# A change to a kernel

A Trainium2 kernel in raw Bass. Each change is traced through the code before it is run; then its result is given, and at the end why.

## The inputs

From the reference program:

~~~python
D_MODEL = 1024
BATCH = 1
SEQ = 512
DEPTH = 2
MEM_LEN = 256
EPS = 1e-6
ATTN_HEADS = 4
ATTN_HEAD_DIM = 64
ATTN_WIDTH = ATTN_HEADS * ATTN_HEAD_DIM
DILATED_PATTERNS = ((128, 1), (512, 4), (2048, 16))
WINDOW_BLOCK = 128
ROPE_THETA = 500000.0
ROPE_DIM = ATTN_HEAD_DIM // 4
CONV_GROUPS = 4
CONV_WIDTH = D_MODEL // 4
CONV_K = 3
GDN_HEADS = 4
GDN_HEAD_DIM = 128
GDN_WIDTH = GDN_HEADS * GDN_HEAD_DIM
GDN_CONV_K = 4
GDN_CHUNK = 64
MIX_WIDTH = ATTN_WIDTH + CONV_WIDTH + GDN_WIDTH
IN_SPLITS = (ATTN_WIDTH, ATTN_WIDTH, ATTN_WIDTH,
             CONV_WIDTH, CONV_WIDTH, CONV_WIDTH,
             GDN_WIDTH, GDN_WIDTH, GDN_WIDTH, GDN_HEADS, GDN_HEADS, GDN_WIDTH)
IN_WIDTH = 3 * ATTN_WIDTH + 3 * CONV_WIDTH + 4 * GDN_WIDTH + 2 * GDN_HEADS
XATTN_HEADS = 4
XATTN_HEAD_DIM = D_MODEL // XATTN_HEADS
XATTN_WIDTH = XATTN_HEADS * XATTN_HEAD_DIM
FFN_HIDDEN = -(-8 * D_MODEL // (3 * 256)) * 256
GRID_W = 64
CTX_LEN = 256
HEAD_DIM = 64
ROPE_THETA_2 = 10000.0
def setup_inputs(seed=0):
    out = dict(first_inputs(seed))
    for name, value in second_inputs(seed + 1).items():
        if name != "x":
            out[name + "_2"] = value
    return out
def setup_inputs(seed=0):
    import zlib
    import numpy as np
    out = dict(_drawn_inputs(seed))
    spreads = {}
    factors = {'gdn_norm': 3.819,
     'norm_xattn_pre': 2.991,
     'norm_xattn_post': 2.98,
     'norm_ffn_pre': 2.729,
     'norm_ffn_post': 3.915,
     'ctx_2': 8.0,
     'c_ctx_2': 3.63,
     'mod_b_2': 8.0,
     'norm_g_2': 8.0,
     'a_q_gain_2': 8.0,
     'a_k_gain_2': 8.0,
     'b_sink_2': 8.0,
     'c_dw_b_2': 60.599,
     'c_ln_g_2': 32.172,
     'c_ln_b_2': 64.0,
     'd_rpb_2': 169.419}
    for name, (base, spread) in spreads.items():
        noise = np.random.default_rng([zlib.crc32(name.encode()), seed]).standard_normal(out[name].shape)
        drawn = base * np.exp(spread * noise) if base else spread * noise
        out[name] = __import__('jax').numpy.asarray(drawn.astype(out[name].dtype))
    for name, factor in factors.items():
        out[name] = (out[name] * factor).astype(out[name].dtype)
    return out
~~~

## The kernel

This version passes the check below. Parts that the changes do not touch are left out, as marked.

~~~python
from contextlib import ExitStack
import numpy as np
import concourse.bass as bass
from concourse import mybir
P = 128
D = 1024
KC = D // P
S = 512
TT = S // P
M = 256
MT = M // P
DEPTH = 2
# ... lines 13 to 23 left out
CC = 4
# ... lines 25 to 219 left out
class Book:
# ... lines 221 to 228 left out
    def done(self, name, *key, by=1):
        self.count[name] = self.count.get(name, 0) + by
        self.mark((name, *key), name, self.count[name])
        return self.sem(name), by
    def loaded(self, name, *key):
        return self.done(name, *key, by=16)
    def when(self, *event):
        name, value = self.known.marks[event] if self.known else ("start", 1)
        if name == "bank_free":
            n, use = self.known.jobs[value]
            name, value = f"bank_free{n}", use + 1
        return self.sem(name), value
# ... lines 241 to 245 left out
        assert key not in self.jobs, key
# ... lines 247 to 255 left out
    def filled(self, *key):
        return self.done("bank_filled", *key)
    def bank(self, eng, banks, *key):
        eng.wait_ge(*self.when("bank_filled", *key))
        return banks[self.known.jobs[key][0] if self.known else 0]
    def freed(self, *key, also=None):
        n = self.known.jobs[key][0] if self.known else 0
        if also:
            self.mark(also, "bank_free", key)
        return self.sem(f"bank_free{n}"), 1
    def tile_used(self, *key):
        self.tiles += 1
        if key:
            self.mark(("bank_filled", *key), "w_used", self.tiles)
        return self.sem("w_used"), 1
def build(nc, dram, out, book, stop=None):
    f32, f32r, i32 = mybir.dt.float32, mybir.dt.float32r, mybir.dt.int32
    ALU, ACT, AX = mybir.AluOpType, mybir.ActivationFunctionType, mybir.AxisListType
    done, loaded, when = book.done, book.loaded, book.when
    pc, cc = param_columns(), const_columns()
    ctx = ExitStack()
    sems = {}
    def sem(name):
        if name not in sems:
            sems[name] = ctx.enter_context(nc.semaphore(name))
        return sems[name]
    book.sem = sem
    def sb(stack, name, shape, dt=f32):
        return stack.enter_context(nc.sbuf_tensor(name, shape, dt))
    with ctx:
        hT = sb(ctx, "hT", [P, KC, S])
        w_raw = sb(ctx, "w_raw", [P, RAW, KC * P])
        w_hi = sb(ctx, "w_hi", [P, SPLIT, KC * P], f32r)
        w_lo = sb(ctx, "w_lo", [P, SPLIT, KC * P], f32r)
        par = sb(ctx, "par", [P, pc.n])
        con = sb(ctx, "con", [P, cc.n])
        rope_t = sb(ctx, "rope_t", [P, 2, S])
        rstd = sb(ctx, "rstd", [P, S])
        mod = sb(ctx, "mod", [P, DEPTH, 3 * KC, 2])
        mod_sum = sb(ctx, "mod_sum", [P, 2, P])
        mod_gain = sb(ctx, "mod_gain", [P, 2, KC])
        cond = sb(ctx, "cond", [P, KC, 2])
        col = sb(ctx, "col", [P, 256])
# ... lines 299 to 306 left out
            mod_raw = sb(a1, "mod_raw", [P, 2, KC * P])
        with ExitStack() as a2:
            x_inv = sb(a2, "x_inv", [P, TT, S])
            xt_inv = sb(a2, "xt_inv", [P, TT, S])
            at_mat = sb(a2, "at_mat", [P, TT, S])
            rel_t = sb(a2, "rel_t", [P, TT, S])
# ... lines 313 to 320 stand in the diff
        top = ExitStack()
        ctx.enter_context(top)
        sb(top, "region_a", [P, KC * (S + M) * 2 + KC * M])
        with ExitStack() as u1:
            g_qkv = sb(u1, "g_qkv", [P, 12, S])
            g_gate = sb(u1, "g_gate", [P, GH, S])
            with ExitStack() as u1a:
                a_qk = sb(u1a, "a_qk", [P, 4, S])
# ... lines 329 to 335 stand in the diff
                acc = sb(u1a, "acc", [P, 2, S])
                pos = sb(u1a, "pos", [P, S], i32)
                ab = sb(u1a, "ab", [8, S])
            with ExitStack() as u1b:
                attn_t = sb(u1b, "attn_t", [P, TT, S])
                k_dec = sb(u1b, "k_dec", [P, TT, S])
# ... lines 342 to 348 left out
        with ExitStack() as u2:
            xq = sb(u2, "xq", [P, KC, S])
            xk = sb(u2, "xk", [P, KC, M])
            xv = sb(u2, "xv", [P, KC, M])
            y_x = sb(u2, "y_x", [P, KC, S])
            m_in = sb(u2, "m_in", [P, KC, M])
# ... lines 355 to 361 stand in the diff
            f_lo = sb(u3, "f_lo", [P, FC, S], f32r)
        with ExitStack() as u4:
            cT = sb(u4, "cT", [P, KC, M])
            with ExitStack() as u5:
                e_q = sb(u5, "e_q", [P, 2 * CC, S + M])
                e_kd = sb(u5, "e_kd", [P, 4, S + M])
                e_vt = sb(u5, "e_vt", [P, 6, 2 * P])
# ... lines 369 to 376 stand in the diff
                d_k = sb(u6, "d_k", [P, CC, S + M])
                d_vt = sb(u6, "d_vt", [P, 6, 4 * P])
                d_q = sb(u6, "d_q", [P, CC, S])
                d_g = sb(u6, "d_g", [P, CC, S])
                c_g = sb(u6, "c_g", [P, CC, S])
                c_u = sb(u6, "c_u", [P, CC, S + CT - 1])
                c_y = sb(u6, "c_y", [P, CC, S])
                d_v = sb(u6, "d_v", [P, CC, S + M])
        banks = [ctx.enter_context(nc.psum_tensor(f"bank{i}", [P, 512], f32)) for i in range(BANKS)]
# ... lines 386 to 392 left out
        ones, ident = C("ones"), C("ident")
        filled, freed = book.filled, book.freed
        def claim(pe, *key, hold=False):
            return book.claim(pe, banks, *key, hold=hold)
        def bank(eng, *key):
            return book.bank(eng, banks, *key)
# ... lines 399 to 431 left out
        def product(pe, *args, **options):
            for _ in product_steps(pe, *args, **options):
                pass
        def product_steps(pe, key, inputs, kc=KC, width=P, need=None):
            outs = [claim(pe, name, *key, hold=True) for name, _, _, _ in inputs]
            for k in range(kc):
                t, b = divmod(blocks[0], KC)
                if b == 0:
                    pe.wait_ge(sem("w_split"), t + 1)
                if need:
                    for event in need(k):
                        pe.wait_ge(*when(*event))
                wh = w_hi[:, t % SPLIT, b * P:b * P + width]
                wl = w_lo[:, t % SPLIT, b * P:b * P + width]
                for i, (name, hi, lo, n) in enumerate(inputs):
                    o = outs[i][:width, :n]
                    pe.matmul(o, wh, hi[:, k, :n], start=k == 0, stop=False)
                    pe.matmul(o, wh, lo[:, k, :n], start=False, stop=False)
                    mm = pe.matmul(o, wl, hi[:, k, :n], start=False, stop=k == kc - 1)
                    last = i == len(inputs) - 1
                    if k == kc - 1 and not last:
                        mm.then_inc(*filled(name, *key))
                if b == KC - 1:
                    mm.then_inc(*book.tile_used(*((name, *key) if k == kc - 1 else ())))
                elif k == kc - 1:
                    mm.then_inc(*filled(name, *key))
                blocks[0] += 1
                if k == kc - 1:
                    for name, _, _, _ in inputs:
                        book.release(name, *key)
                yield
        def pre_norm_act(act, key, gain, src, hi, n, sources, after=(), between=None):
            for c in range(KC):
# ... lines 465 to 468 left out
                act.activation(hi[:, c, :n], src[:, c, :n], ACT.Copy, scale=G(gain, c)).then_inc(*done("hi", *key, c))
# ... lines 470 to 473 left out
        def squares_act(act, key, src, n, wait=None):
# ... lines 475 to 480 left out
        def rms_act(act, key, n, scale=1.0 / D):
            b = bank(act, "ssq", *key)
            act.activation(col[:, 0:n // P], b[:, 0:n // P], ACT.Sqrt, bias=C("eps"), scale=scale)\
               .then_inc(*freed("ssq", *key, also=("rms", *key)))
        def rstd_act(act, key, n):
            b = bank(act, "rstd", *key)
            act.activation(rstd[:, :n], b[:, :n], ACT.Copy).then_inc(*freed("rstd", *key, also=("rstd_in", *key)))
# ... lines 488 to 496 left out
        def spread_dve(dve, key, n):
# ... lines 498 to 501 left out
            for t in range(m):
                op = dve.tensor_scalar(spread[:, P * t:P * t + P], ident, col[:, 4 + t:5 + t], None, ALU.mult)
            op.then_inc(*done("spread", *key))
        def pre_norm_dve(dve, key, gain, src, hi, lo, n):
            for c in range(KC):
                dve.wait_ge(*when("hi", *key, c))
                dve.scalar_tensor_tensor(out=lo[:, c, :n], in0=src[:, c, :n], scalar=G(gain, c),
                                         in1=hi[:, c, :n].bitcast(f32), op0=ALU.mult, op1=ALU.subtract)\
# ... lines 510 to 512 left out
        def post_norm_act(act, key, y):
            for c in range(KC):
                b = bank(act, "y", *key, c)
                act.activation(y[:, c, :], b[:, :], ACT.Copy).then_inc(*freed("y", *key, c, also=("y_in", *key, c)))
# ... lines 517 to 535 left out
        def split_act(act, src, c, key, n=S, hi=None):
            act.activation((a_hi if hi is None else hi)[:, c, :n], src, ACT.Copy).then_inc(*done("hi", *key, c))
        def split_dve(dve, src, c, key, n=S, hi=None, lo=None):
            dve.wait_ge(*when("hi", *key, c))
            dve.tensor_tensor((a_lo if lo is None else lo)[:, c, :n], src,
                              (a_hi if hi is None else hi)[:, c, :n].bitcast(f32), ALU.subtract)\
               .then_inc(*done("lo", *key, c))
        def inputs_ready(key):
            return lambda k: [("hi", *key, k), ("lo", *key, k)]
        def att_scores_pe(pe, key, u, unit):
            for i, (k0, nk, mms, _) in enumerate(unit["parts"]):
                b = claim(pe, "s", *key, u, i)
                for j, (q, k) in enumerate(mms):
                    mm = pe.matmul(b[:, :nk], q, k, start=j == 0, stop=j == len(mms) - 1)
                mm.then_inc(*filled("s", *key, u, i))
        def att_turn_pe(pe, key, u, unit, s):
            pe.wait_ge(*when("p", *key, u))
            c = 0
# ... lines 554 to 560 stand in the diff
            for u in us:
                for i in range(len(units[u]["parts"])):
                    pe.wait_ge(*when("pt_in", *key, u, i))
            head_no = units[us[0]]["head"]
            spans = {}
            for u in us:
                for k0, nk, _, _ in units[u]["parts"]:
                    for kt in range(k0 // P, (k0 + nk) // P):
                        q0 = units[u]["q0"]
                        lo, hi = spans.get(kt, (q0, q0))
                        spans[kt] = (min(lo, q0), max(hi, q0 + P))
            order = sorted(spans, key=lambda kt: spans[kt][0] - spans[kt][1])
            base = units[us[0]]["q0"]
            for o in range(len(vt(0, head_no))):
                b = claim(pe, "o", *key, us[-1], o)
                for n, kt in enumerate(order):
                    lo, hi = spans[kt]
                    v = vt(kt, head_no)[o]
                    mm = pe.matmul(b[:v.shape[-1], lo - base:hi - base], v, pt[:, kt, lo - base:hi - base],
                                   start=n == 0, stop=n == len(order) - 1, skip_group_check=True)
                mm.then_inc(*filled("o", *key, us[-1], o))
        def head_end(units, u):
# ... lines 583 to 609 stand in the diff
                    m = C("zero").broadcast_to([P, nk]) if mask is None else mask
# ... lines 611 to 617 stand in the diff
                    c += nk
                dve.wait_ge(*when("s_in", *key, u, len(parts) - 1))
                if u >= 2:
                    dve.wait_ge(*when("p", *key, u - 2))
                dve.tensor_scalar(att_col(u, 2), att_col(u, len(parts) - 1), -1.0, None, ALU.mult)\
                   .then_inc(*done("max", *key, u))
            def divide(u):
                n = sum(nk for _, nk, _, _ in units[u]["parts"])
                dve.wait_ge(*when("exp", *key, u))
                if units[u].get("sink") is not None:
                    dve.tensor_tensor(att_col(u, 3), att_col(u, 3), att_col(u, 5), ALU.add)\
                       .then_inc(*done("sum_sink", *key, u))
# ... lines 630 to 636 stand in the diff
                    if before:
                        before(u)
# ... lines 639 to 669 stand in the diff
            return 3 * int(name[2]) + {"gq": 0, "gk": 1, "gv": 2}[name[:2]]
        def conv_index(name):
            return int(name[2]) + {"gq": 0, "gk": 4, "gv": 8}[name[:2]]
        def att_units(l):
            units = []
            for h in range(AH):
                lo = AD * (h % 2)
                for t in range(TT):
                    q = a_qk[lo:lo + AD, 2 * (h // 2), P * t:P * t + P]
                    k = a_qk[lo:lo + AD, 2 * (h // 2) + 1, 0:P * (t + 1)]
                    units.append({"head": h, "group": h, "q0": P * t,
                                  "parts": [(0, P * (t + 1), [(q, k)], cmask[:, P * (TT - 1 - t):S])]})
            return units
        def in_product_pe(pe, l):
            for i, (name, _, width) in enumerate(JOBS):
                product(pe, (l,), [(name, a_hi, a_lo, S)], width=width,
                        need=inputs_ready(("mix", l)) if i == 0 else None)
# ... lines 687 to 690 left out
        def in_product_dve(dve, l):
# ... lines 692 to 695 left out
            for name, _, width in JOBS:
# ... lines 697 to 757 left out
        def in_product_act(act, l):
            for i, name in enumerate(GDN):
                act.wait_ge(*when("tap", l, i, GK - 1))
                act.activation(g_qkv[:, g_index(name), :], acc[:, i % 2, :], ACT.Silu).then_inc(*done("silu", l, i))
            for h in range(GH):
                act.wait_ge(*when("gate_in", l, h))
                act.activation(g_gate[:, h, :], g_gate[:, h, :], ACT.Silu).then_inc(*done("gate", l, h))
# ... lines 765 to 797 left out
        def att_take_act(l):
            def take(act, u):
# ... lines 800 to 943 left out
        def gdn_act(act, l):
# ... lines 945 to 952 left out
            act.activation(cols(EX), cols(EX), ACT.Exp, scale=-1.0).then_inc(*done("exp_z", l))
            act.activation(cols(BE).rearrange("p (n h) -> p n h", h=GH),
                           cols(AB, 2 * NH).rearrange("p (n h) -> p n h", h=2 * GH)[:, :, GH:2 * GH],
                           ACT.Exp, scale=-1.0).then_inc(*done("exp_b", l))
# ... lines 957 to 959 left out
            act.activation(cols(EX), cols(EX), ACT.Ln, bias=ones[:, 0:1]).then_inc(*done("ln_z", l))
            act.wait_ge(*when("kd", l))
            act.activation(cols(CD), cols(DC + NH), ACT.Exp).then_inc(*done("chunk_decay", l))
            act.activation(cols(KD), cols(KD), ACT.Exp).then_inc(*done("k_decay", l))
            act.activation(cols(NB), cols(DC), ACT.Exp).then_inc(*done("exp_d", l))
            b = bank(act, "l2", l)
            act.activation(cols(L2), b[:, 0:NH], ACT.Sqrt, bias=C("eps_q"), scale=float(GD)).then_inc(*done("rms_q", l))
            act.activation(cols(L2 + NH), b[:, NH:2 * NH], ACT.Sqrt, bias=C("eps"))\
               .then_inc(*freed("l2", l, also=("rms_k", l)))
            for n in range(TT):
                b = bank(act, "row", l, n, 0)
                act.activation(dec[:, n, :], b[:, :], ACT.Exp).then_inc(*done("dec", l, n))
                act.wait_ge(*when("rel_in", l, n))
                act.activation(rel_t[:, n, :], rel_t[:, n, :], ACT.Exp).then_inc(*done("rel", l, n))
            for n in range(TT):
# ... lines 975 to 984 left out
                op.then_inc(*freed("vt", l, n, also=("vbeta", l, n)))
            for n in range(TT):
                b = bank(act, "x1", l, n)
                act.activation(x_inv[:, n, :], b[:, :], ACT.Copy).then_inc(*freed("x1", l, n, also=("x", l, 0, n)))
            for s in range(1, 7):
                for n in range(TT):
# ... lines 991 to 993 left out
                    act.activation(yv[:, n, :], b[:, :], ACT.Copy).then_inc(*freed("y", l, s, n, also=("y_in", l, s, n)))
            for n in range(TT):
# ... lines 996 to 998 left out
                act.activation(yv[:, 2 + n % 2, :], b[:, :], ACT.Copy).then_inc(*freed("vn", l, n, also=("vn_in", l, n)))
# ... lines 1000 to 1015 left out
        def gdn_dve(dve, l):
# ... lines 1017 to 1049 left out
            def diag(n, w):
                i = 4 * n + w
                if i >= 2:
                    dve.wait_ge(*when("bank_filled", "row", l, (i - 2) // 4, (i - 2) % 4))
# ... lines 1054 to 1079 left out
            for n in range(TT):
# ... lines 1081 to 1099 left out
                dve.tensor_tensor(xt3, over_heads(ident), xt3, ALU.subtract).then_inc(*done("xt", l, 0, n))
            for s in range(1, 7):
                for n in range(TT):
                    if s >= 2:
                        dve.wait_ge(*when("bank_filled", "y", l, s - 1, n))
# ... lines 1105 to 1140 left out
            for n in range(TT):
                if n >= 2:
                    dve.wait_ge(*when("bank_filled", "o_row", l, n - 2))
# ... lines 1144 to 1158 left out
        LAT, CTX = slice(0, S), slice(S, S + M)
        PARTS = (("lat", hT, LAT, S, 0), ("ctx", None, CTX, M, 1))
        EJ = even_jobs()
# ... lines 1162 to 1164 left out
        def mod_gain_dve(dve, i):
            g = par[:, pc[f"norm_g{i}"][0]:pc[f"norm_g{i}"][0] + KC]
            if i:
                dve.wait_ge(*when("shifted_in", 0, "ctx", KC - 1))
# ... lines 1169 to 1173 left out
        def mod_norm_act(act, i, p, n, w, sources):
# ... lines 1175 to 1180 left out
            for c in range(KC):
                act.wait_ge(*when("scaled", i, p, c))
                act.activation(b_hi[:, c, o:o + n], mod_tmp(i)[:, c % 2, :n], ACT.Identity, bias=mod[:, i, c, w:w + 1])\
                   .then_inc(*done("hi", i, p, c))
        def mod_tmp(i):
            return e_t if i == 0 else c_y
        def mod_norm_dve(dve, i, p, n, w):
# ... lines 1188 to 1194 left out
            for c in range(KC + 1):
# ... lines 1196 to 1200 left out
                if c:
                    e = c - 1
                    dve.wait_ge(*when("hi", i, p, e))
# ... lines 1204 to 1209 left out
        def both(name):
            return [(f"{name}/lat", b_hi, b_lo, S), (f"{name}/ctx", b_hi[:, :, S:], b_lo[:, :, S:], M)]
# ... lines 1212 to 1218 left out
        E_GATE = [n for n, _, _ in EJ if n[1] == "g"]
        NORMED = ["ak"] + [f"aq{c}" for c in range(CC)]
        ROPED = ["ak", "bk"] + [f"{x}q{c}" for x in "ab" for c in range(CC)]
# ... lines 1222 to 1231 left out
        def even_prep_pe(pe):
# ... lines 1233 to 1238 left out
            for i, name in enumerate(ROPED):
                pe.wait_ge(*(when("e_normed", name, "lat") if name in NORMED else when("e_in", name, "lat")))
                b = claim(pe, "e_swap", name)
                pe.matmul(b[:, :], C("rope2"), e_place(name)[:, LAT], start=True, stop=True).then_inc(*filled("e_swap", name))
            for j, name in enumerate(("av", "bv")):
                pe.wait_ge(*when("e_in", name, "ctx"))
# ... lines 1245 to 1249 left out
        def even_prep_act(act):
            for i, name in enumerate(NORMED):
                for p, _, sl, n, _ in PARTS:
                    if i >= 2:
                        act.wait_ge(*when("e_normed", NORMED[i - 2], p))
                    act.activation(e_t[:, i % 2, sl], e_place(name)[:, sl], ACT.Square).then_inc(*done("e_sq", name, p))
                for p, _, sl, n, _ in PARTS:
                    b = bank(act, "e_ssq", name, p)
                    act.activation(e_t[:, i % 2, sl], b[:, :n], ACT.Sqrt, bias=C("eps"), scale=1.0 / AD)\
                       .then_inc(*freed("e_ssq", name, p, also=("e_rms", name, p)))
            for j, name in enumerate(("av", "bv")):
                for g in range(2):
                    b = bank(act, "e_vt", name, g)
                    n = 4 if g == 0 else 2
                    act.activation(e_vt[:, 4 * g:4 * g + n, P * j:P * j + P],
                                   b[:, :P * n].rearrange("p (t n) -> p t n", n=P), ACT.Copy)\
                       .then_inc(*freed("e_vt", name, g, also=("e_vt_in", name, g)))
            for j, name in enumerate(("ak", "bk")):
                act.wait_ge(*when("e_roped", name))
                for g in range(2):
                    for half in range(2):
                        act.activation(e_kd[AD * half:AD * half + AD, 2 * j + g, :],
                                       e_place(name)[AD * g:AD * g + AD, :], ACT.Copy)\
                           .then_inc(*done("e_kd", j, g, half))
        def even_prep_dve(dve):
            dve.tensor_scalar(col[:, 8:9], G("q_gain", 0), AD ** -0.5, None, ALU.mult).then_inc(*done("q_gain8"))
            dve.wait_ge(*when("q_gain8"))
            for i, name in enumerate(NORMED):
                for p, _, sl, n, _ in PARTS:
                    dve.wait_ge(*when("e_rms", name, p))
                    dve.reciprocal(e_t[:, i % 2, sl], e_t[:, i % 2, sl]).then_inc(*done("e_rrms", name, p))
                    dve.wait_ge(*when("e_rrms", name, p))
                    dve.scalar_tensor_tensor(out=e_place(name)[:, sl], in0=e_place(name)[:, sl],
                                             scalar=G("k_gain", 0) if name == "ak" else col[:, 8:9],
                                             in1=e_t[:, i % 2, sl], op0=ALU.mult, op1=ALU.mult)\
                       .then_inc(*done("e_normed", name, p))
            dve.wait_ge(*when("axial"))
            for i, name in enumerate(ROPED):
                x = e_place(name)[:, LAT]
                t = e_t[:, i % 2, LAT]
                if i >= 2:
                    dve.wait_ge(*when("e_roped", ROPED[i - 2]))
                else:
                    dve.wait_ge(*when("e_normed", NORMED[-1], "ctx"))
                    dve.wait_ge(*when("e_normed", NORMED[-2], "ctx"))
                b = bank(dve, "e_swap", name)
                dve.tensor_tensor(t, b[:, :], rope_t[:, 1, :], ALU.mult)\
                   .then_inc(*freed("e_swap", name, also=("e_sin", name)))
                dve.tensor_tensor(x, x, rope_t[:, 0, :], ALU.mult).then_inc(*done("e_cos", name))
                dve.wait_ge(*when("e_sin", name))
                dve.wait_ge(*when("e_cos", name))
                dve.tensor_tensor(x, x, t, ALU.add).then_inc(*done("e_roped", name))
        def even_units():
            units = []
            for x in range(2):
                for h in range(QH):
                    lo, g = AD * (h % 2), h // 4
                    q = e_q[lo:lo + AD, CC * x + h // 2, :]
                    k = e_kd[lo:lo + AD, 2 * x + g, :]
                    sink = G("sink", h) if x else None
                    for t in range(TT):
                        qt = q[:, P * t:P * t + P]
                        a, z = (0, TT) if x == 0 else (max(0, t - 1), min(TT, t + 2))
                        mask = bmask[:, P * (a - t + 1):P * (z - t + 1)] if x else None
                        units.append({"head": QH * x + h, "group": (x, h, "lat"), "q0": P * t, "sink": sink,
                                      "parts": [(P * a, P * (z - a), [(qt, k[:, P * a:P * z])], mask),
                                                (S, M, [(qt, k[:, CTX])], None)]})
                    for t in range(MT):
                        qt = q[:, S + P * t:S + P * t + P]
                        units.append({"head": QH * x + h, "group": (x, h, "ctx"), "q0": S + P * t, "sink": sink,
                                      "parts": [(S, M, [(qt, k[:, CTX])], None)]})
            return units
        def even_values(kt, h):
            x, g = h // QH, (h % QH) // 4
            return [e_vt[:, kt, P * x + AD * g:P * x + AD * g + AD]]
        def even_take(units):
            def take(act, u):
                h = units[u]["head"]
                lo = AD * (h % 2)
                sl, n = (LAT, S) if units[u]["group"][2] == "lat" else (CTX, M)
                b = bank(act, "o", "even", u, 0)
# ... lines 1331 to 1359 stand in the diff
            for c in range(KC):
                product(pe, (0, c), both("e_y"), need=inputs_ready(("e_mix",)) if c == 0 else None)
        def even_out_dve(dve):
            for c in range(KC):
                for p, _, sl, n, w in PARTS:
                    b = bank(dve, f"e_y/{p}", 0, c)
# ... lines 1366 to 1369 left out
        def odd_in_pe(pe):
            for i, (name, _, _, with_ctx) in enumerate(OJ):
                product(pe, (1,), both(name) if with_ctx else both(name)[:1], need=mod_ready(1) if i == 0 else None)
        def odd_in_act(act):
            for name, _, _, with_ctx in OJ:
                c, kind = int(name[2]), name[:2]
                b = bank(act, f"{name}/lat", 1)
                if kind == "cv":
                    act.activation(c_u[:, c, CT // 2:CT // 2 + S], b[:, :], ACT.Copy)\
                       .then_inc(*freed(f"{name}/lat", 1, also=("c_val", c)))
                elif kind == "cl":
                    act.activation(c_g[:, c, :], b[:, :], ACT.Sigmoid)\
                       .then_inc(*freed(f"{name}/lat", 1, also=("c_glu", c)))
                elif kind == "cg":
                    act.wait_ge(*when("c_in", c))
                    act.activation(c_g[:, c, :], b[:, :], ACT.Silu)\
                       .then_inc(*freed(f"{name}/lat", 1, also=("c_gate", c)))
                elif kind == "dg":
                    act.activation(d_g[:, c, :], b[:, :], ACT.Silu)\
                       .then_inc(*freed(f"{name}/lat", 1, also=("d_gate", c)))
                elif kind == "dq":
                    act.activation(d_q[:, c, :], b[:, :], ACT.Copy, scale=AD ** -0.5)\
                       .then_inc(*freed(f"{name}/lat", 1, also=("dq", c)))
                else:
                    to = d_k if kind == "dk" else d_v
                    act.activation(to[:, c, LAT], b[:, :], ACT.Copy).then_inc(*freed(f"{name}/lat", 1, also=(kind, c, "lat")))
                    b = bank(act, f"{name}/ctx", 1)
                    act.activation(to[:, c, CTX], b[:, :M], ACT.Copy).then_inc(*freed(f"{name}/ctx", 1, also=(kind, c, "ctx")))
# ... lines 1398 to 1448 left out
        def conformer_act(act):
# ... lines 1450 to 1455 left out
            act.activation(spread[:, :], b[:, :], ACT.Sqrt, bias=C("eps"), scale=1.0 / (CC * P))\
               .then_inc(*freed("c_var", also=("c_std",)))
            for c in range(CC):
                act.wait_ge(*when("c_scaled", c))
                act.activation(c_y[:, c, :], c_y[:, c, :], ACT.Silu, bias=G("ln_b", c)).then_inc(*done("c_silu", c))
        def odd_turn_pe(pe):
            for kt in range(6):
                pe.wait_ge(*when("dv", CC - 1, "ctx"))
                b = claim(pe, "d_vt", kt)
                for c in range(CC):
                    mm = pe.transpose(b[:, P * c:P * c + P], d_v[:, c, P * kt:P * kt + P], ident)
                mm.then_inc(*filled("d_vt", kt))
        def odd_turn_act(act):
            for kt in range(6):
                b = bank(act, "d_vt", kt)
                act.activation(d_vt[:, kt, :], b[:, :], ACT.Copy).then_inc(*freed("d_vt", kt, also=("d_vt_in", kt)))
        ROWS15, WIDE = 2 * NROW - 1, 127
        def load_bias(act, h):
            rows = dram["rpb_rows"]
            if h == 0:
                act.wait_ge(*when("bank_filled", "dg3/lat", 1))
# ... lines 1477 to 1481 left out
        def odd_units():
            units = []
            for h in range(QH):
                lo, c = AD * (h % 2), h // 2
                for t in range(TT):
                    q = d_q[lo:lo + AD, c, P * t:P * t + P]
                    at = GW * (NROW - 1 - 2 * t)
                    units.append({"head": h, "group": h, "q0": P * t,
                                  "parts": [(0, S, [(q, d_k[lo:lo + AD, c, LAT])], d_bias[:, h % 2, at:at + S]),
                                            (S, M, [(q, d_k[lo:lo + AD, c, CTX])], None)]})
            return units
        def bias_dve(dve, h):
# ... lines 1494 to 1497 left out
            dve.tensor_tensor(x, x, col_mask[:, None, :].broadcast_to([P, ROWS15 - 1, GW]), ALU.add)\
               .then_inc(*done("bias", h))
            dve.wait_ge(*when("bias", h))
        def odd_take(act, u):
# ... lines 1502 to 1504 left out
            act.activation(d_q[lo:lo + AD, h // 2, :], b[0:AD, :], ACT.Copy)\
# ... lines 1506 to 1509 left out
        def odd_out_act(act):
            for c in range(KC):
                act.wait_ge(*(when("c_out", c) if c < CC else when("d_gated", c - CC)))
                split_act(act, (c_y if c < CC else d_q)[:, c % CC, :], c, ("d_mix",), hi=b_hi)
        def odd_out_dve(dve):
# ... lines 1515 to 1517 left out
                dve.tensor_tensor(d_q[:, c, :], d_q[:, c, :], d_g[:, c, :], ALU.mult).then_inc(*done("d_gated", c))
            for c in range(KC):
                split_dve(dve, (c_y if c < CC else d_q)[:, c % CC, :], c, ("d_mix",), hi=b_hi, lo=b_lo)
        def second_pe(pe):
            for p, _, _, n, _ in PARTS:
                mod_norm_pe(pe, 0, p, n)
# ... lines 1524 to 1531 stand in the diff
            odd_in_pe(pe)
            conformer_pe(pe)
            odd_turn_pe(pe)
            attention_pe(pe, ("odd",), odd_units(), d_s, d_pt,
                         lambda kt, h: [d_vt[:, kt, AD * h:AD * h + AD]],
                         need=[("d_vt_in", 5), ("dq", CC - 1), ("dk", CC - 1, "ctx")])
            for c in range(KC):
                product(pe, (1, c), [("d_y", b_hi, b_lo, S)], need=inputs_ready(("d_mix",)) if c == 0 else None)
            ssq_pe(pe, ("final",), S)
            rstd_pe(pe, ("final",), S)
        def second_act(act):
            act.wait_ge(*when("bank_filled", "y", "f_post", DEPTH - 1, KC - 1))
            act.dma_start(cT[:, :, :], dram["ctxT"]).then_inc(*loaded("c_in2"))
            act.dma_start(rope_t[:, :, :], dram["axial"]).then_inc(*loaded("axial"))
            act.dma_start(bmask[:, :], dram["band_mask"]).then_inc(*loaded("bmask"))
            mod_norm_act(act, 0, "lat", S, 0, lambda c: ("h", "f_post", DEPTH - 1, c))
# ... lines 1548 to 1554 stand in the diff
            odd_in_act(act)
            conformer_act(act)
            odd_turn_act(act)
            load_bias(act, 0)
            load_bias(act, 1)
            act.dma_start(col_mask[:, :], dram["column_mask"]).then_inc(*loaded("col_mask"))
            attention_act(act, ("odd",), odd_units(), d_s, d_pt, odd_take)
# ... lines 1562 to 1568 left out
        def second_dve(dve):
            mod_gain_dve(dve, 0)
            for p, _, _, n, w in PARTS:
# ... lines 1572 to 1574 left out
            attention_dve(dve, ("even",), even_units(), e_s)
            even_gate_dve(dve)
            even_out_dve(dve)
            mod_gain_dve(dve, 1)
            for p, _, _, n, w in PARTS:
                mod_norm_dve(dve, 1, p, n, w)
            conformer_dve(dve)
            attention_dve(dve, ("odd",), odd_units(), d_s,
# ... lines 1583 to 1597 left out
        def x_units(l):
            units = []
            for h in range(XH):
                for t in range(TT):
                    mms = [(xq[:, 2 * h + j, P * t:P * t + P], xk[:, 2 * h + j, :]) for j in range(2)]
                    units.append({"head": h, "group": h, "q0": P * t, "parts": [(0, M, mms, None)]})
            return units
        def memory_product_pe(pe, l):
            for c in range(2 * KC):
                product(pe, (l, c), [("kv", m_hi, m_lo, M)], need=inputs_ready(("mem", l)) if c == 0 else None)
# ... lines 1608 to 1611 left out
            for g in range(4):
                pe.wait_ge(*when("kv_in", l, 2 * KC - 1))
                b = claim(pe, "xvt", l, g)
                for j in range(4):
                    c = 4 * (g % 2) + j
                    mm = pe.transpose(b[:, P * j:P * j + P], xv[:, c, P * (g // 2):P * (g // 2) + P], ident)
                mm.then_inc(*filled("xvt", l, g))
        def memory_act(act, l):
            act.wait_ge(*when("vn_in", l, TT - 1))
            act.wait_ge(*when("bank_filled", "go", l, TT - 1))
            act.dma_start(m_in[:, :, :], dram["memT"]).then_inc(*loaded("m_in", l))
        def memory_norm_act(act, l):
            pre_norm_act(act, ("mem", l), f"mem{l}", m_in, m_hi, M, lambda c: ("m_in", l))
            rstd_act(act, ("mem", l), M)
# ... lines 1626 to 1655 left out
        def x_take_act(l):
            def take(act, u):
                h = u // TT
                for o in range(2):
                    c = 2 * h + o
                    b = bank(act, "o", "x", l, u, o)
                    act.activation(tmp[:, c, :], b[:, :], ACT.Copy).then_inc(*freed("o", "x", l, u, o, also=("x_out", l, c)))
# ... lines 1663 to 1665 left out
        def ffn_pe(pe, l):
# ... lines 1667 to 1674 left out
            for c in range(KC):
                product(pe, ("f_post", l, c), [("y", f_hi, f_lo, S)], kc=FC,
                        need=inputs_ready(("hid", l)) if c == 0 else None)
# ... lines 1678 to 1702 left out
        def ffn_act(act, l):
            def silu(j):
                r = 4 * (j % 2)
                act.wait_ge(*when("gate_s", l, j))
                act.activation(tmp[:, r + 1, :], tmp[:, r, :], ACT.Silu).then_inc(*done("f_silu", l, j))
# ... lines 1708 to 1716 left out
        def modulation_dve(dve, l, j):
            for c in modulation_chunks(j):
                dve.wait_ge(*when(f"mod_in{c % 2}", l, c))
                if c:
                    dve.wait_ge(*when("bank_filled", "mod", l, c - 1))
# ... lines 1722 to 1754 left out
        def rope_table_dve(dve):
# ... lines 1756 to 1767 left out
            for w, quarter in ((0, 0.25), (1, 0.0)):
# ... lines 1769 to 1774 left out
                dve.tensor_scalar(rope_t[:, w, :], r, -3.1415925, None, ALU.max).then_inc(*done("angle", w))
                dve.wait_ge(*when("angle", w))
        def rope_table_act(act):
            for w in range(2):
                act.wait_ge(*when("angle", w))
                act.activation(rope_t[:, w, :], rope_t[:, w, :], ACT.Sin).then_inc(*done("rope_table", w))
# ... lines 1781 to 1787 left out
        def _(pe):
            pe.wait_ge(*when("params", 1))
            pe.wait_ge(*when("cond"))
            for l in layers:
                in_product_pe(pe, l)
                att_prep_pe(pe, l)
                attention_pe(pe, ("att", l), att_units(l), s_buf, p_t,
                             lambda kt, h: [a_vt[:, kt, AD * h:AD * h + AD]],
                             need=[("roped", l, i) for i in range(4)] + [("avt_in", l, 1)])
                gdn_pe(pe, l)
                for c in range(KC):
                    product(pe, ("mix_post", l, c), [("y", a_hi, a_lo, S)],
                            need=inputs_ready(("out", l)) if c == 0 else None)
# ... lines 1801 to 1806 left out
                attention_pe(pe, ("x", l), x_units(l), x_s, x_pt,
                             lambda kt, h: [xvt[:, kt, XD * h + P * o:XD * h + P * o + P] for o in range(2)],
                             need=[("xq_in", l, KC - 1), ("xvt_in", l, 3)])
                for c in range(KC):
                    product(pe, ("x_post", l, c), [("y", a_hi, a_lo, S)],
                            need=inputs_ready(("xo", l)) if c == 0 else None)
# ... lines 1813 to 1820 left out
        def _(sp):
# ... lines 1822 to 1825 left out
        def _(pool):
            split_weights(pool)
        @block.scalar
        def _(act):
# ... lines 1830 to 1833 left out
            act.activation(cond[:, :, :], par[:, pc["cond"][0]:pc["cond"][0] + 2 * KC].rearrange("p (k c) -> p k c", c=2),
                           ACT.Silu).then_inc(*done("cond"))
            for l in layers:
# ... lines 1837 to 1845 left out
                pre_norm_act(act, ("x", l), f"x_pre{l}", hT, a_hi, S, lambda c: ("h", "mix_post", l, c),
                             between=lambda: memory_turn_act(act, l))
# ... lines 1848 to 1862 left out
        def _(dve):
# ... lines 1864 to 1922 left out
~~~

## The check

Each version is built for the chip and then run in the instruction-level simulator with its race detector on. The run must end, and the outputs must be finite and agree with the reference within bounds. A version can fail by a data race, a semaphore race, a deadlock, NaN or inf, wrong values, a read of memory that it has not written, or a refusal by the build. The simulator fills memory that was never written with NaN and refuses most reads of bytes that still belong to an earlier tile.

## Change 1, to the kernel above

~~~diff
--- before.py
+++ after.py
@@ -313,8 +313,9 @@
         with ExitStack() as a3:
             b_hi = sb(a3, "b_hi", [P, KC, S + M], f32r)
             b_lo = sb(a3, "b_lo", [P, KC, S + M], f32r)
+            e_gate_a = sb(a3, "e_gate_a", [P, 2, S + M])
         with ExitStack() as a4:
-            d_s = sb(a4, "d_s", [P, 2, S + M])
+            d_s = sb(a4, "d_s", [P, 3, S + M])
             d_pt = sb(a4, "d_pt", [P, 6, S])
             d_bias = sb(a4, "d_bias", [P, 2, 15 * GW])
             col_mask = sb(a4, "col_mask", [P, GW])
@@ -329,7 +330,7 @@
                 a_v = sb(u1a, "a_v", [P, 2, S])
                 cv_in = sb(u1a, "cv_in", [P, 3, S])
                 a_vt = sb(u1a, "a_vt", [P, TT, AH * AD])
-                s_buf = sb(u1a, "s_buf", [P, 2, S])
+                s_buf = sb(u1a, "s_buf", [P, 3, S])
                 p_t = sb(u1a, "p_t", [P, TT, S])
                 cmask = sb(u1a, "cmask", [P, S])
                 pad = sb(u1a, "pad", [P, 2, S + 8])
@@ -355,7 +356,7 @@
             m_hi = sb(u2, "m_hi", [P, KC, M], f32r)
             m_lo = sb(u2, "m_lo", [P, KC, M], f32r)
             xvt = sb(u2, "xvt", [P, MT, D])
-            x_s = sb(u2, "x_s", [P, 2, M])
+            x_s = sb(u2, "x_s", [P, 3, M])
             x_pt = sb(u2, "x_pt", [P, MT, S])
         with ExitStack() as u3:
             f_hi = sb(u3, "f_hi", [P, FC, S], f32r)
@@ -369,8 +370,9 @@
                 bmask = sb(u5, "bmask", [P, 3 * P])
                 e_t = sb(u5, "e_t", [P, 2, S + M])
                 with ExitStack() as u5a:
-                    e_s = sb(u5a, "e_s", [P, 2, S + M])
+                    e_s = sb(u5a, "e_s", [P, 3, S + M])
                     e_pt = sb(u5a, "e_pt", [P, 6, S])
+                    e_gate_u = sb(u5a, "e_gate_u", [P, 3, S + M])
                 with ExitStack() as u5b:
                     e_raw = sb(u5b, "e_raw", [P, 4, S + M])
             with ExitStack() as u6:
@@ -554,7 +556,7 @@
             for i, (k0, nk, _, _) in enumerate(unit["parts"]):
                 b = claim(pe, "pt", *key, u, i)
                 for j in range(nk // P):
-                    mm = pe.transpose(b[:, P * j:P * j + P], s[:, u % 2, c:c + P], ident)
+                    mm = pe.transpose(b[:, P * j:P * j + P], s[:, u % s.shape[1], c:c + P], ident)
                     c += P
                 mm.then_inc(*filled("pt", *key, u, i))
         def att_values_pe(pe, key, units, us, pt, vt):
@@ -583,27 +585,35 @@
             return u == len(units) - 1 or units[u + 1]["group"] != units[u]["group"]
         def group_of(units, u):
             return [v for v in range(u + 1) if units[v]["group"] == units[u]["group"]]
-        def attention_pe(pe, key, units, s, pt, vt, need=()):
+        def attention_pe(pe, key, units, s, pt, vt, need=(), fill=None):
             for event in need:
                 pe.wait_ge(*when(*event))
+            ahead = s.shape[1] - 1
             pending = None
-            for u in range(len(units) + 2):
+            for u in range(len(units) + ahead + 1):
                 if u < len(units):
                     att_scores_pe(pe, key, u, units[u])
+                if fill:
+                    next(fill, None)
                 if pending is not None:
                     att_values_pe(pe, key, units, group_of(units, pending), pt, vt)
                     pending = None
-                if 1 <= u <= len(units):
-                    att_turn_pe(pe, key, u - 1, units[u - 1], s)
-                    if head_end(units, u - 1):
-                        pending = u - 1
+                v = u - ahead
+                if 0 <= v < len(units):
+                    att_turn_pe(pe, key, v, units[v], s)
+                    if head_end(units, v):
+                        pending = v
+            if fill:
+                for _ in fill:
+                    pass
         def att_col(u, i):
             return col[:, 16 + 8 * (u % 2) + i:17 + 8 * (u % 2) + i]
         def attention_dve(dve, key, units, s, before=None):
+            ns = s.shape[1]
             def maxima(u):
                 parts = units[u]["parts"]
-                if u >= 2:
-                    dve.wait_ge(*when("bank_filled", "pt", *key, u - 2, len(units[u - 2]["parts"]) - 1))
+                if u >= ns:
+                    dve.wait_ge(*when("bank_filled", "pt", *key, u - ns, len(units[u - ns]["parts"]) - 1))
                 c = 0
                 for i, (k0, nk, _, mask) in enumerate(parts):
                     b = bank(dve, "s", *key, u, i)
@@ -611,7 +621,7 @@
                     if i:
                         dve.wait_ge(*when("s_in", *key, u, i - 1))
                     first = units[u]["sink"] if units[u].get("sink") is not None else -3.0e38
-                    dve.tensor_tensor_reduce(s[:, u % 2, c:c + nk], b[:, :nk], m, 1.0,
+                    dve.tensor_tensor_reduce(s[:, u % ns, c:c + nk], b[:, :nk], m, 1.0,
                                              att_col(u, i - 1) if i else first, ALU.add, ALU.max,
                                              att_col(u, i))\
                        .then_inc(*freed("s", *key, u, i, also=("s_in", *key, u, i)))
@@ -630,7 +640,7 @@
                     dve.wait_ge(*when("sum_sink", *key, u))
                 dve.reciprocal(att_col(u, 4), att_col(u, 3)).then_inc(*done("rsum", *key, u))
                 dve.wait_ge(*when("rsum", *key, u))
-                dve.tensor_scalar(s[:, u % 2, :n], s[:, u % 2, :n], att_col(u, 4), None, ALU.mult)\
+                dve.tensor_scalar(s[:, u % ns, :n], s[:, u % ns, :n], att_col(u, 4), None, ALU.mult)\
                    .then_inc(*done("p", *key, u))
             for u in range(len(units) + 1):
                 if u < len(units):
@@ -639,31 +649,35 @@
                     maxima(u)
                 if u:
                     divide(u - 1)
-        def attention_act(act, key, units, s, pt, take):
-            pending, last_out = None, None
-            for u in range(len(units) + 2):
+        def attention_act(act, key, units, s, pt, take, between=None):
+            ns = s.shape[1]
+            pending = None
+            for u in range(len(units) + ns):
                 if u < len(units):
                     n = sum(nk for _, nk, _, _ in units[u]["parts"])
                     act.wait_ge(*when("max", *key, u))
                     if units[u].get("sink") is not None:
                         act.activation(att_col(u, 5), units[u]["sink"], ACT.Exp, bias=att_col(u, 2))\
                            .then_inc(*done("exp_sink", *key, u))
-                    act.activation(s[:, u % 2, :n], s[:, u % 2, :n], ACT.Exp, bias=att_col(u, 2),
+                    act.activation(s[:, u % ns, :n], s[:, u % ns, :n], ACT.Exp, bias=att_col(u, 2),
                                    accum_out=att_col(u, 3)).then_inc(*done("exp", *key, u))
                 if pending is not None:
                     take(act, pending)
-                    last_out, pending = pending, None
-                if 1 <= u <= len(units):
-                    unit = units[u - 1]
+                    pending = None
+                v = u - ns + 1
+                if 0 <= v < len(units):
+                    unit = units[v]
                     for i, (k0, nk, _, _) in enumerate(unit["parts"]):
-                        b = bank(act, "pt", *key, u - 1, i)
-                        base = units[group_of(units, u - 1)[0]]["q0"]
+                        b = bank(act, "pt", *key, v, i)
+                        base = units[group_of(units, v)[0]]["q0"]
                         q0 = unit["q0"] - base
                         act.activation(pt[:, k0 // P:(k0 + nk) // P, q0:q0 + P],
                                        b[:, :nk].rearrange("p (k q) -> p k q", q=P), ACT.Copy)\
-                           .then_inc(*freed("pt", *key, u - 1, i, also=("pt_in", *key, u - 1, i)))
-                    if head_end(units, u - 1):
-                        pending = u - 1
+                           .then_inc(*freed("pt", *key, v, i, also=("pt_in", *key, v, i)))
+                    if head_end(units, v):
+                        pending = v
+                if between:
+                    between(u)
         JOBS = in_jobs()
         GDN = [n for n, _, _ in JOBS if n[:2] in ("gk", "gq", "gv")]
         def g_index(name):
@@ -1331,29 +1345,42 @@
                 act.activation(e_q[lo:lo + AD, h // 2, sl], b[0:AD, :n], ACT.Copy)\
                    .then_inc(*freed("o", "even", u, 0, also=("e_out", h, units[u]["group"][2])))
             return take
-        def even_gate_pe(pe):
+        GATE_STEPS = KC
+        def even_gate(c):
+            if c < 2:
+                return e_t[:, c, :]
+            if c < 4:
+                return e_gate_a[:, c - 2, :]
+            if c < 7:
+                return e_gate_u[:, c - 4, :]
+            return rope_t[:, :, :].rearrange("p a b -> p (a b)")[:, :S + M]
+        def even_gate_steps(pe):
             for name in E_GATE:
-                product(pe, (0,), both(name))
+                yield from product_steps(pe, (0,), both(name))
+        def even_gate_take_act(act, u):
+            c, rest = divmod(u - 1, GATE_STEPS)
+            c -= 1
+            if rest == 0 and 0 <= c < KC:
+                for p, _, sl, n, _ in PARTS:
+                    b = bank(act, f"{E_GATE[c]}/{p}", 0)
+                    act.activation(even_gate(c)[:, sl], b[:, :n], ACT.Copy)\
+                       .then_inc(*freed(f"{E_GATE[c]}/{p}", 0, also=("e_gate_raw", c, p)))
         def even_gate_act(act):
-            for i, name in enumerate(E_GATE):
-                c = int(name[2]) + (CC if name[0] == "b" else 0)
-                for p, _, sl, n, _ in PARTS:
-                    if i >= 2:
-                        act.wait_ge(*when("e_gated", c - 2, p))
-                    b = bank(act, f"{name}/{p}", 0)
-                    act.activation(e_t[:, i % 2, sl], b[:, :n], ACT.Silu)\
-                       .then_inc(*freed(f"{name}/{p}", 0, also=("e_gate", c, p)))
-            for c in range(KC):
+            for c in range(KC + 2):
+                if c < KC:
+                    g = even_gate(c)
+                    act.wait_ge(*when("e_gate_raw", c, "lat"))
+                    act.wait_ge(*when("e_gate_raw", c, "ctx"))
+                    act.activation(g, g, ACT.Silu).then_inc(*done("e_gate", c))
+                if c >= 2:
+                    act.wait_ge(*when("e_gated", c - 2))
+                    split_act(act, e_q[:, c - 2, :], c - 2, ("e_mix",), n=S + M, hi=b_hi)
+        def even_gate_dve(dve):
+            for c in range(KC):
+                dve.wait_ge(*when("e_gate", c))
                 for p in ("lat", "ctx"):
-                    act.wait_ge(*when("e_gated", c, p))
-                split_act(act, e_q[:, c, :], c, ("e_mix",), n=S + M, hi=b_hi)
-        def even_gate_dve(dve):
-            for c in range(KC):
-                for p, _, sl, n, _ in PARTS:
-                    dve.wait_ge(*when("e_gate", c, p))
                     dve.wait_ge(*when("e_out", 2 * c + 1, p))
-                    dve.tensor_tensor(e_q[:, c, sl], e_q[:, c, sl], e_t[:, c % 2, sl], ALU.mult)\
-                       .then_inc(*done("e_gated", c, p))
+                dve.tensor_tensor(e_q[:, c, :], e_q[:, c, :], even_gate(c), ALU.mult).then_inc(*done("e_gated", c))
             for c in range(KC):
                 split_dve(dve, e_q[:, c, :], c, ("e_mix",), n=S + M, hi=b_hi, lo=b_lo)
         def even_out_pe(pe):
@@ -1524,8 +1551,8 @@
             even_in_pe(pe)
             even_prep_pe(pe)
             attention_pe(pe, ("even",), even_units(), e_s, e_pt, even_values,
-                         need=[("e_roped", ROPED[-1]), ("e_kd", 1, 1, 1), ("e_vt_in", "bv", 1)])
-            even_gate_pe(pe)
+                         need=[("e_roped", ROPED[-1]), ("e_kd", 1, 1, 1), ("e_vt_in", "bv", 1)],
+                         fill=even_gate_steps(pe))
             even_out_pe(pe)
             for p, _, _, n, _ in PARTS:
                 mod_norm_pe(pe, 1, p, n)
@@ -1548,7 +1575,8 @@
             mod_norm_act(act, 0, "ctx", M, 1, lambda c: ("c_in2",))
             even_in_act(act)
             even_prep_act(act)
-            attention_act(act, ("even",), even_units(), e_s, e_pt, even_take(even_units()))
+            attention_act(act, ("even",), even_units(), e_s, e_pt, even_take(even_units()),
+                          between=lambda u: even_gate_take_act(act, u))
             even_gate_act(act)
             mod_norm_act(act, 1, "lat", S, 0, lambda c: ("h2", "lat", c))
             mod_norm_act(act, 1, "ctx", M, 1, lambda c: ("h2", "ctx", c))
~~~

### Trace

1. The diff, in order.
 - `e_gate_a` [P,2,768] is added behind `b_hi`/`b_lo`.
 - `d_s`, `s_buf`, `x_s` and `e_s` go from 2 to 3 slots, and `e_gate_u` [P,3,768] is added behind `e_pt`.
 - `att_turn_pe` indexes `s` modulo its slot count.
 - `attention_pe` turns unit u-2 instead of u-1 and advances a `fill` generator once per trip.
 - `attention_dve` waits on the transposes of u-3.
 - `attention_act` copies `pt` of u-2 and calls `between(u)` at the end of each trip.
 - Gate products move into even attention as `fill`. ACT drains them raw into `even_gate(c)`, and Silu, gating and split follow.
 - The call sites pass `fill` and `between`.

2. Space. In `region_a`, `b_hi` and `b_lo` take 2*8*768 = 12288 words and `e_gate_a` 1536, giving 13824 against 8*768*2+2048 = 14336. In the u regions, u5 is cT 2048 + e_q 6144 + e_kd 3072 + e_vt 1536 + bmask 384 + e_t 1536 + e_s 2304 + e_pt 3072 + e_gate_u 2304 = 22400 words. With FC = 22, u3 is 2*22*512 = 22528. u2 is 22272. The printed regions stay under u3, so the additions fit.

3. Are score slots overwritten early? `maxima(u)` writes slot u%3 after `when("bank_filled", "pt", *key, u - ns, ...)`. Unit 3 waits for PE's last transpose of unit 0, unit 50 for unit 47, unit 95 for unit 92. The transpose completion closes it.

4. `att_col` still alternates over two sets. Does unit 2 overwrite unit 0's columns? DVE runs `divide(0)` before `maxima(2)`, and `divide(0)` waits for exp(0), which followed max(0); columns 0 and 1 are therefore finished. Column 2 is written after `when("p", *key, u - 2)`. ACT writes columns 3 and 5 of unit 2 after max(2), hence after p(0). Column 4 of unit 2 also follows p(0). Two sets suffice.

5. `pt` reuse between groups: ACT sets `pending` at a head end. On its next trip `take(act, pending)` waits for the value matmul before copying v+1. PE issues values(pending) before turn(v+1). The order holds.

6. Gate storage. c = 0,1 use `e_t`; its RoPE readers finish before scores, since PE needs `e_roped`, and ACT's exp follows those scores through DVE. c = 7 uses 768 of the 1024 words of `rope_t`, also past its readers by that chain. c = 2,3 use `e_gate_a`, c = 4..6 use `e_gate_u`. Every slot gets lat and ctx columns before Silu, which waits on both raw events. Gating waits on Silu and both attention outputs. `split_act` into `b_hi` starts after all gate takes, so gate products no longer read it. Data and names agree.

7. Trip counts: QH = 8, so 2*8*(4+2) = 96 units. PE runs 96+2+1 = 99 trips, ACT 96+3 = 99. Eight products of KC = 8 steps occupy PE trips 0..63. `divmod(u - 1, 8)` followed by `c -= 1` takes c=0 at u=9, c=4 at u=41, c=7 at u=65. All eight are drained, at the end of PE trip 8c+7 plus two ACT trips.

8. Does delaying the drain interact with the PSUM claims? `outs = [claim(... hold=True) ...]` takes two banks, held for eight trips. `book.release` after the last k makes them claimable again, while `freed` comes only from the ACT take. PSUM has 8 banks per partition, as the Trainium skill's PSUM page gives, and each bank tensor here is [P,512] fp32, a whole bank. The body of `Book.claim` is left out; a reused bank must still wait for its `bank_free` count.

9. By hand near c=0. Units 0..3 are lat (two parts), 4,5 ctx (one part), 6..9 lat. At PE trip 7 the fill step finishes gate 0 and releases G1,G2; the other six banks are F1..F6. Claims that follow:
 - trip 7: turn(5), one `pt`;
 - trip 8: scores(8), two `s`; gate 1, two held; values of the group ending at 5, one `o`; turn(6), two `pt`;
 - trip 9: scores(9), two `s`; turn(7), two `pt`.
 One plus two plus two plus one uses six banks. With oldest-released-first, turn(6) then receives G1.

10. Can ACT free G1 there? It must reach `between(9)`. Before that its trip 8 needs `bank(act, "pt", ..., 6, i)`, filled by turn(6), and trip 9 needs max(9), which needs scores(9). Both lie after the claim of G1 on PE. PE waits for `bank_free` of G1, ACT waits for `pt` of unit 6, and DVE waits for the scores of unit 9. Nothing else increments G1's free semaphore. That is a closed cycle.

11. Does another rotation escape? Round robin that skips held banks reaches G1 or G2 within the same six claims, since only six others exist. Even giving G1 to scores(8) or gate 1 blocks PE earlier. Before scores(9) there are eight claims, with two banks newly held. An escape needs F banks reused repeatedly while G1,G2 are passed over, a choice aware of the drain time. The printed lines do not show one, and the omitted allocator leaves this point open.

12. Weights: `blocks` advances in the same job order, because even_in precedes the gates and even_out follows. Generator suspension preserves each accumulation group; other matmuls go to other banks while the pair is held. Gate index c equals E_GATE order, as the removed two-slot scheme `i % 2` against `c % 2` already required.

13. Weighing: the slot, column, alias and trip-count checks close. What remains is the gate banks, released on PE at trip 7 and freed by ACT only at trip 9, with eight claims before scores(9) and six spare banks. Under ordinary rotation PE stops in turn(6) and the engines wait in a ring on every schedule. The forecast is deadlock, weakened by the unseen choice of bank; were that choice to avoid the gate pair, the riskiest access, the raw gate copy into `e_t`, would be closed by the `e_roped` to scores to max chain.

Verdict before the run: it deadlocks (chance of passing: 42 in 100).

### Result

The version deadlocked.

~~~text
DeadlockException: Deadlock detected!
simulate(): machine quiescent with 22 timeline(s) still parked — deadlock:
  core 0 I-10754: parked on SemWait { wait: SyncWait { sync_type: semaphore, id: 113, ant_name: Some("bank_free4"), wait_mode: sem_ge_imm, wait_value: Some(100), wait_reg: None }, receive_overhead_ns: 29 }
  core 0 I-14644: parked on SemWait { wait: SyncWait { sync_type: semaphore, id: 105, ant_name: Some("w_used"), wait_mode: sem_ge_reg, wait_value: None, wait_reg: Some("Pool_tmp_14627") }, receive_overhead_ns: 35 }
  core 0 I-16631: parked on SemWait { wait: SyncWait { sync_type: semaphore, id: 150, ant_name: Some("max"), wait_mode: sem_ge_imm, wait_value: Some(73), wait_reg: None }, receive_overhead_ns: 8 }
[cut]
~~~

## Trying a fix

Steps 8 to 11 found this ring. In the cut message, `max` 73 is 2*(16+16)+9, unit 8, so PE likely stopped in scores(8), before step 9's turn(6), on `bank_free4` 100. ACT must drain at trip 8c+7, before awaiting any later claim.

~~~diff
--- before.py
+++ after.py
@@ -662,4 +662,6 @@
                     act.activation(s[:, u % ns, :n], s[:, u % ns, :n], ACT.Exp, bias=att_col(u, 2),
                                    accum_out=att_col(u, 3)).then_inc(*done("exp", *key, u))
+                if between:
+                    between(u)
                 if pending is not None:
                     take(act, pending)
@@ -677,6 +679,4 @@
                     if head_end(units, v):
                         pending = v
-                if between:
-                    between(u)
         JOBS = in_jobs()
         GDN = [n for n, _, _ in JOBS if n[:2] in ("gk", "gq", "gv")]
@@ -1359,5 +1359,5 @@
                 yield from product_steps(pe, (0,), both(name))
         def even_gate_take_act(act, u):
-            c, rest = divmod(u - 1, GATE_STEPS)
+            c, rest = divmod(u + 1, GATE_STEPS)
             c -= 1
             if rest == 0 and 0 <= c < KC:
~~~

Gate c now drains at ACT trip 8c+7, after the exponential and before `take` and the `pt` copies. That needs scores(8c+7) and the fill step, both before PE's next claim, so any bank rotation can pass. The last drain is at u=63. Storage is unchanged, and the `e_t` and `rope_t` readers remain ordered before scores. The remaining risk is a second fault in the new gate buffers or the left-out allocator, hidden until now. Chance of passing: 85 in 100.

The patched version passed the check.

The pass confirms that draining at trip 8c+7 cures the ring; the patched version was not run on a chip. No run tested the call's new place alone, so "before awaiting any later claim" is stricter than was shown: the parked ACT had already finished trip 7. The patch gives up slack: the `pt` copies of those trips now follow the gate drain. "any bank rotation can pass" rests on the left-out allocator. No other printed call of `attention_act` passes `between`.

## Why change 1 failed

The rule comes from the code: a bank's drain must not lie behind work that needs that bank. `book.release` makes a gate bank claimable on PE, but only ACT's `bank_free` increment empties it.

Before the change, `even_gate_pe` ran after `attention_pe` and `even_gate_act` after `attention_act`, so no attention scores stood between a gate product and its drain. A chip would hang too: the Trainium skill's page on debugging hangs names unsatisfiable semaphore waits as a cause.

The trace in hindsight. The forecast of a deadlock was right. Steps 8 to 10 decided it: released on PE at trip 7, freed by ACT at u = 9. The ring was right, its site was not.

Step 9, "turn(6) then receives G1", was conditional on oldest-released-first, and does not describe this run: PE never completed scores(8), which come before turn(6). Step 10, "ACT waits for `pt` of unit 6, and DVE waits for the scores of unit 9", is false: ACT waits for max of unit 8, and DVE likely for its scores. Step 13, "PE stops in turn(6)", falls likewise.

Steps 9 to 11 rested on the left-out `claim`. Step 11, "within the same six claims", is one claim short: six other banks can serve six claims, so a round robin reaches G1 or G2 by the seventh, in turn(6), at the latest. Step 11 had named scores(9)'s earlier neighbour, "giving G1 to scores(8)", as a place where PE blocks sooner. The result settles its doubt: the allocator's choice did not avoid the gate pair, and the patched version passed with the drain moved to trip 8c+7.

To carry over. When products that hold PSUM banks are interleaved with another loop on the tensor engine, list what the draining engine must wait for between the bank's release and its drain, and check that none of it comes after the next claim of that bank.
